# A change to a kernel

A Trainium2 kernel in Tile for eight cores. Each change is traced through the code before it is run; then its result is given, and at the end why.

## The inputs

From the reference program:

~~~python
D_MODEL = 1024
BATCH = 1
SEQ = 512
DEPTH = 1
D_RNN = D_MODEL
RNN_BLOCKS = 8
RNN_BLOCK_W = D_RNN // RNN_BLOCKS
CONV_RNN = 4
RG_LRU_C = 8.0
DIFF_HEADS = 4
DIFF_HEAD_DIM = 64
DIFF_QK = DIFF_HEADS * 2 * DIFF_HEAD_DIM
DIFF_WIDTH = DIFF_HEADS * 2 * DIFF_HEAD_DIM
FOX_HEADS = 8
FOX_HEAD_DIM = 64
FOX_WIDTH = FOX_HEADS * FOX_HEAD_DIM
N_BUCKETS = 32
MAX_EXACT = N_BUCKETS // 2
MAX_DISTANCE = 128
Q_BLOCK = 128
D_FF = ((8 * D_MODEL // 3 + 127) // 128) * 128
CONV_FFN = 3
N_BRANCH = 3
EPS = 1e-6
IN_WIDTHS = (D_RNN, D_RNN, DIFF_QK, DIFF_QK, DIFF_WIDTH, FOX_WIDTH, FOX_WIDTH, FOX_WIDTH, FOX_HEADS, N_BRANCH * D_MODEL)
N_IN = int(sum(IN_WIDTHS))
IN_SPLITS = tuple(int(v) for v in np.cumsum(IN_WIDTHS)[:-1])
kernel_name = "hybrid_rglru_diffattn_fox_gated_trunk"
~~~

The reference program's inputs, by name, type and shape, before any split over the cores:

~~~text
x: bfloat16 [1, 512, 1024]
norm1_g: bfloat16 [1, 1024]
w_in: bfloat16 [1, 1024, 8200]
rnn_conv_w: bfloat16 [1, 4, 1024]
rnn_conv_b: bfloat16 [1, 1024]
rg_w_r: bfloat16 [1, 8, 128, 128]
rg_b_r: bfloat16 [1, 1024]
rg_w_i: bfloat16 [1, 8, 128, 128]
rg_b_i: bfloat16 [1, 1024]
rg_a: bfloat16 [1, 1024]
diff_lq1: bfloat16 [1, 64]
diff_lk1: bfloat16 [1, 64]
diff_lq2: bfloat16 [1, 64]
diff_lk2: bfloat16 [1, 64]
diff_subln_g: bfloat16 [1, 128]
rel_bias: bfloat16 [32, 4]
fox_b_f: bfloat16 [1, 8]
gate_b: bfloat16 [1, 3, 1024]
w_br_rnn: bfloat16 [1, 1024, 1024]
w_br_diff: bfloat16 [1, 512, 1024]
w_br_fox: bfloat16 [1, 512, 1024]
w_out: bfloat16 [1, 1024, 1024]
norm2_g: bfloat16 [1, 1024]
ffn_up: bfloat16 [1, 1024, 5632]
ffn_conv_w: bfloat16 [1, 3, 5632]
ffn_conv_b: bfloat16 [1, 5632]
ffn_down: bfloat16 [1, 2816, 1024]
final_g: bfloat16 [1024]
~~~

## The kernel

This version passes the check below. Parts that the changes do not touch are left out, as marked.

~~~python
import math
import numpy as np
import ml_dtypes
import concourse.bass as bass
import concourse.tile as tile
from concourse import mybir
BF = mybir.dt.bfloat16
F32 = mybir.dt.float32
HF = mybir.dt.float16
A = mybir.AluOpType
AF = mybir.ActivationFunctionType
AX = mybir.AxisListType
C8 = ("core_a", "core_b", "hbm")
NEG = -1.0e30
def input_shard_spec():
    return {
        "rnn_conv_w": (None, None, C8),
        "rnn_conv_b": (None, C8),
        "rg_w_r": (None, C8, None, None),
        "rg_b_r": (None, C8),
        "rg_w_i": (None, C8, None, None),
        "rg_b_i": (None, C8),
# ... lines 23 to 34 left out
def _bucket(n):
    if n < 16:
        return n
    v = 16 + int(np.float32(np.log(np.float32(n) / np.float32(16.0))) / np.float32(math.log(8.0)) * np.float32(16.0))
    return min(v, 31)
def _consts():
    i = np.arange(128)
    ident = (i[:, None] == i[None, :]).astype(np.float32)
# ... lines 43 to 54 left out
def kernel(tc, ins, outs):
# ... lines 56 to 61 left out
    u_d = nc.dram_tensor("u_scratch", [1, 768], BF)
    NH = 2
    W = 512 // NH
    TH = 4 // NH
    LAM0 = 0.8 - 0.6 * math.exp(0.0)
    ROWS = [(0, 128), (128, 128), (256, 96)]
    with tc.sbuf_pool(name="const", bufs=1) as cp, tc.sbuf_pool(name="wts", bufs=1) as wp, \
# ... lines 69 to 71 left out
        x_t = [ap_.tile([128, 1024], BF, name=f"x_t{t}", tag=f"row{t}") for t in range(4)]
        xs = ins["x"][0].rearrange("(t p) c -> p t c", p=128)
        cpk = cp.tile([128, 4, 128], BF, name="cpk")
# ... lines 75 to 77 left out
        g1row = cp.tile([8, 128], BF, name="g1row")
        nc.gpsimd.dma_start(out=g1row[:], in_=ins["norm1_g"][0].rearrange("(a b) -> a b", b=128))
        relc = cp.tile([33, 1], BF, name="relc")
        nc.vector.memset(relc[32:33, :], NEG)
        nc.scalar.dma_start(out=relc[0:32, :], in_=ins["rel_bias"])
        oh_sb = cp.tile([33, 768], BF, name="oh_sb")
        nc.scalar.dma_start(out=oh_sb[:], in_=oh_d[:, :])
        NP = 14
        prow = cp.tile([NP, 128], BF, name="prow")
# ... lines 87 to 96 left out
        BUFS = {"mm": 2, "s": 2, "t": 2, "o": 2}
        def psum(tag, shape=(128, 512), dt=F32):
            return pp.tile(list(shape), dt, name=tag, tag=tag, bufs=BUFS[tag])
        def mm_ps(shape=(128, 512)):
            return psum("mm", shape)
        yr_all = [rp.tile([128, 8, 256], HF, name=f"yr_all{c}") for c in range(2)]
        yd_all = [rp.tile([128, 8, 128], HF, name=f"yd_all{c}") for c in range(2)]
        yf_all = [rp.tile([64, 8, 256], HF, name=f"yf_all{c}") for c in range(2)]
        m_all = [rp.tile([128, 8, W], BF, name=f"m_all{c}") for c in range(NH)]
        x1_all = [rp.tile([128, 8, W], BF, name=f"x1_all{c}") for c in range(NH)]
        ss_all = [rp.tile([128, 8, TH], F32, name=f"ss_all{c}") for c in range(NH)]
        h_all = [[rp.tile([128, 8, W], BF, name=f"h_all{c}_{j}") for j in range(3)] for c in range(NH)]
        x2_all = [rp.tile([128, 8, TH * 130], BF, name=f"x2_all{c}") for c in range(NH)]
        shared = [*yr_all, *yd_all, *yf_all, *m_all, *x1_all, *ss_all, *[t for l in h_all for t in l], *x2_all]
        with tc.collective(replica_groups=[list(range(8))], shared_outs=[t[:] for t in shared], sems=NH * 10) as cc:
            sem_i = [0]
            def ag(dst, src, pat="R p f -> S p R f"):
                k = sem_i[0]
                sem_i[0] += 1
                inc = cc.remote_dma_broadcast_einops(dst, src, remote_sem=cc.sems[k], repeat=pat)
                cc.wait_inc(cc.sems[k], inc, acquire=[dst])
            ident, anti, maskn, tri = (cpk[:, i, :] for i in range(4))
            w_in = ins["w_in"][0]
            def wslice(dst, src, off, n):
                nc.sync.dma_start(out=dst, in_=src[:, bass.ds(off, n)].rearrange("(k p) c -> p k c", p=128))
            def wtile(name, n=128, tag=None):
                return wp.tile([128, 8, n], BF, name=name, tag=tag or name)
            ident16 = cp.tile([128, 128], HF, name="ident16")
            onesb = cp.tile([128, 128], BF, name="onesb")
            nc.vector.memset(onesb[:], 1.0)
            wz = ap_.tile([128, 512], BF, name="wz", tag="kT")
            nc.vector.memset(wz[:], 0.0)
            mhalf = cp.tile([128, 8], F32, name="mhalf")
            nc.vector.memset(mhalf[:], -0.5)
            onesf = cp.tile([128, 128], F32, name="onesf")
            nc.vector.memset(onesf[:], 1.0)
            ccol = ap_.tile([128, 4, 128], HF, name="ccol")
            nc.vector.memset(ccol[:], 0.0)
            qz = [ap_.tile([128, 256], HF, name=f"qz{c}") for c in range(2)]
            for c in range(2):
                nc.vector.memset(qz[c][:], 0.0)
            xp = ap_.tile([128, 515], HF, name="xp")
            nc.vector.memset(xp[:, 0:3], 0.0)
            qaug = ap_.tile([128, 512], HF, name="qaug")
            kaug = ap_.tile([128, 512], HF, name="kaug")
            nc.vector.memset(qaug[:], 0.0)
            nc.vector.tensor_copy(ident16[:], ident)
            ident16 = ident16[:]
            for i in range(11):
                wps = psum("o", (128, 512))
                nc.tensor.matmul(wps[:], lhsT=onesb[:], rhs=wz[:], start=True, stop=True)
            u_sb = cp.tile([1, 768], BF, name="u_sb")
            ups_u = []
            for lo, n in ((0, 512), (512, 256)):
                ups_ = psum("o", (1, n))
                nc.tensor.matmul(ups_[:], lhsT=relc[:], rhs=oh_sb[:, lo:lo + n], start=True, stop=True)
                ups_u.append((lo, n, ups_))
            for lo, n, ups_ in ups_u:
                nc.scalar.activation(u_sb[:, lo:lo + n], ups_[:], AF.Copy)
            w_xr, w_v, w_dk, w_dq, w_fqk, w_gr = wtile("w_xr"), wtile("w_v", 193), wtile("w_dk"), wtile("w_dq"), wtile("w_fqk"), wtile("w_gr")
            w_g = wp.tile([128, 8, 3, 128], BF, name="w_g")
            wslice(w_xr[:], w_in, pid * 128, 128)
            wr = wp.tile([128, 2, 128], BF, name="wr")
            nc.sync.dma_start(out=wr[:, 0, :], in_=ins["rg_w_r"][0, 0])
            nc.sync.dma_start(out=wr[:, 1, :], in_=ins["rg_w_i"][0, 0])
            wslice(w_dk[:], w_in, (pid // 2) * 128 + 2560, 128)
            nc.sync.dma_start(out=u_d[:, :], in_=u_sb[:])
            wslice(w_dq[:], w_in, (pid // 2) * 128 + 2048, 128)
            wslice(w_v[:, :, 0:128], w_in, (pid // 2) * 128 + 3072, 128)
            hank = cp.tile([128, 512], BF, name="hank")
# ... lines 167 to 170 left out
            bf_c = cp.tile([128, 1], BF, name="bf_c")
# ... lines 172 to 175 left out
            fprow = cp.tile([4, 2, 352], BF, name="fprow")
            nc.sync.dma_start(out=fprow[0:3], in_=ins["ffn_conv_w"][0].rearrange("j (g c) -> j g c", g=2)[:, :, bass.ds(pid * 352, 352)])
            nc.sync.dma_start(out=fprow[3:4], in_=ins["ffn_conv_b"].rearrange("j (g c) -> j g c", g=2)[:, :, bass.ds(pid * 352, 352)])
            for b in range(3):
                wslice(w_g[:, :, b, :], w_in, pid * 128 + (5128 + 1024 * b), 128)
            gps = psum("t", (128, 8), BF)
            nc.tensor.transpose(gps[:], g1row[:], ident[0:8, 0:8])
            g1 = cp.tile([128, 8], F32, name="g1")
            nc.vector.tensor_copy(g1[:], gps[:])
            ss = ap_.tile([128, 4], F32, name="ss")
            rstd = ap_.tile([128, 4], F32, name="rstd")
            diag = ap_.tile([128, 4, 128], HF, name="diag")
            hT = ap_.tile([128, 8, 512], HF, name="hT")
            for t in range(4):
                junk = ap_.tile([128, 1024], BF, name="junk", tag="av" if t % 2 == 0 else "a2")
                if t % 2 == 0:
                    nc.scalar.activation(junk[:], x_t[t][:], AF.Square, scale=1.0 / 32, accum_out=ss[:, t:t + 1])
                else:
                    nc.vector.scalar_tensor_tensor(junk[:], x_t[t][:], 1.0 / 1024, x_t[t][:], A.mult, A.mult, accum_out=ss[:, t:t + 1])
                    h2 = slice(t - 1, t + 1)
                    nc.vector.tensor_scalar(ss[:, h2], ss[:, h2], 1e-6, None, A.add)
                    nc.gpsimd.tensor_tensor(rstd[:, h2], ss[:, h2], mhalf[:, 0:2], A.pow)
            for t in range(4):
                nc.vector.tensor_scalar(diag[:, t, :], ident, rstd[:, t:t + 1], None, A.mult)
            for hh_ in range(2):
                for kp, tag in enumerate(("mm", "s", "mm", "s")):
                    ps = psum(tag, (128, 2, 256))
                    for k2 in range(2):
                        kd = kp * 2 + k2
                        for t2 in range(2):
                            t = 2 * hh_ + t2
                            nc.tensor.matmul(ps[:, k2, t2 * 128:(t2 + 1) * 128], lhsT=x_t[t][:, kd * 128:(kd + 1) * 128], rhs=diag[:, t, :], start=True, stop=True)
                    for k2 in range(2):
                        kd = kp * 2 + k2
# ... lines 210 to 214 left out
            lqk = cp.tile([128, 4, 64], BF, name="lqk")
            for i, n in enumerate(("diff_lq1", "diff_lk1", "diff_lq2", "diff_lk2")):
                nc.gpsimd.dma_start(out=lqk[:, i, :], in_=ins[n].to_broadcast([128, 64]))
            nc.gpsimd.memset(qaug[64:65, :], -1.0)
            nc.gpsimd.memset(qaug[96:97, :], -1.0)
            trif = cp.tile([128, 128], F32, name="trif")
            nc.gpsimd.tensor_copy(trif[:], tri)
            ups = [ap_.tile([128, 2, 514], HF, name=f"up{j}") for j in range(3)]
            for u in ups:
                nc.gpsimd.memset(u[:, :, 0:2], 0.0)
            hhz = [ap_.tile([128, W], BF, name=f"hhz{c}") for c in range(NH)]
            for c in range(NH):
                nc.gpsimd.memset(hhz[c][:], 0.0)
            def proj(w, ps, ks=range(8), rhs=None):
                for kd in ks:
                    nc.tensor.matmul(ps, lhsT=w[:, kd, :], rhs=(hT[:, kd, :] if rhs is None else rhs(kd)), start=(kd == 0), stop=(kd == 7))
            pps = psum("t", (128, NP), BF)
            nc.tensor.transpose(pps[:], prow[:], ident[0:NP, 0:NP])
            pc = cp.tile([128, NP], F32, name="pc")
            nc.vector.tensor_copy(pc[:], pps[:])
            cw, cb, g2c, fgc = pc[:, 1:5], pc[:, 5:6], pc[:, 12:13], pc[:, 13:14]
            pch = cp.tile([128, 5], F32, name="pch")
            lnh = cp.tile([128, 1], F32, name="lnh")
            nc.gpsimd.memset(lnh[:], math.log(0.5))
            cdiag = cp.tile([128, 4, 128], HF, name="cdiag")
# ... lines 240 to 242 left out
            sgl = cp.tile([128, 1], F32, name="sgl")
            nc.vector.tensor_scalar(sgl[:], pc[:, 11:12], 1.0 - LAM0, None, A.mult)
            def ls_a(e, zz):
                nc.vector.scalar_tensor_tensor(e, zz, -1.0, zz, A.mult, A.min)
                nc.scalar.activation(e, e, AF.Exp)
            def ls_b(e):
                nc.scalar.activation(e, e, AF.Ln, bias=1.0)
            def ls_c(dst, e, zz):
                nc.vector.scalar_tensor_tensor(dst, zz, 0.0, e, A.min, A.subtract)
            lsa = cp.tile([128, 1], F32, name="lsa")
            lse1 = cp.tile([128, 1], F32, name="lse1")
# ... lines 254 to 256 left out
            sp4 = cp.tile([128, 2], F32, name="sp4")
# ... lines 258 to 262 left out
            kT = ap_.tile([128, 512], HF, name="kT", tag="kT")
# ... lines 264 to 269 left out
            xcb = ap_.tile([128, 512], HF, name="xcb")
# ... lines 271 to 278 left out
            for i in range(2):
                ps = mm_ps()
                nc.tensor.matmul(ps[:], lhsT=wr[:, i, :], rhs=xcb[:], start=True, stop=True)
                tt = ap_.tile([128, 512], F32, name=f"tgate{i}", tag=f"tgate{i}")
                nc.scalar.activation(tt[:], ps[:], AF.Tanh, scale=0.5, bias=pch[:, i:i + 1])
                tri_t.append(tt)
            tr, ti = tri_t
            av = ap_.tile([128, 512], F32, name="av", tag="av")
            a2 = ap_.tile([128, 512], F32, name="a2", tag="a2")
            def unit_s(L, score):
                s = psum("s", (128, L))
                score(s)
                nm = tp.tile([128, 1], F32, name="nm", bufs=4)
                nc.vector.tensor_reduce(nm[:], s[:], AX.X, A.max, negate=True)
                p = tp.tile([128, 512], HF, name="p", bufs=4)
                l = tp.tile([128, 1], F32, name="l", bufs=4)
                nc.scalar.activation(p[:, 0:L], s[:], AF.Exp, bias=nm[:], accum_out=l[:])
                return p, l
            def unit_r(u):
                rl = tp.tile([128, 1], F32, name="rl", bufs=4)
                nc.vector.reciprocal(rl[:], u[1][:])
                return u[0], rl
            def unit_t(L, p, rhs, dt, act):
# ... lines 302 to 307 left out
                pt = tp.tile([128, 512], HF, name="pt", bufs=3)
# ... lines 309 to 313 left out
            vv = ap_.tile([128, 4, 192], HF, name="vv")
            z = ap_.tile([128, 4], F32, name="z")
            def vproj(t):
                ps = mm_ps((128, 193))
                for kd in range(8):
                    nc.tensor.matmul(ps[:], lhsT=hT[:, kd, t * 128:(t + 1) * 128], rhs=w_v[:, kd, :], start=(kd == 0), stop=(kd == 7))
                nc.vector.tensor_copy(vv[:, t, :], ps[:, 0:192])
                nc.vector.tensor_scalar(z[:, t:t + 1], ps[:, 192:193], bf_c[:, 0:1], None, A.add)
            def d_s(a, c):
                L = 256 if a == 0 else 512
                off = 256 if a == 0 else 0
                def score(s):
                    nc.tensor.matmul(s[:], lhsT=qz[c][:, a * 128:(a + 1) * 128], rhs=kT[:, 0:L], start=True, stop=False)
                    nc.tensor.matmul(s[:], lhsT=anti, rhs=hank[:, off:off + L], start=False, stop=True)
                return unit_s(L, score)
            def d_t(a, u):
                return unit_t(256 if a == 0 else 512, u[0], ident16, HF, False)
            def pv(o, pt, vcols, nb, swap=False):
                for b in range(nb):
                    x_, y_ = pt[:, b * 128:(b + 1) * 128], vv[:, b, vcols]
                    nc.tensor.matmul(o, lhsT=y_ if swap else x_, rhs=x_ if swap else y_, start=(b == 0), stop=(b == nb - 1))
            yd = [ap_.tile([128, 128], HF, name=f"yd{c}") for c in range(2)]
            def d_pv1(a, u, pt):
                o = psum("o", (128, 128))
                pv(o[:], pt, slice(0, 128), 2 + 2 * a)
                rc = tp.tile([128, 1], F32, name="rc")
                nc.vector.tensor_tensor(rc[:], u[1][:], lam[:], A.mult)
                o1 = tp.tile([128, 128], F32, name="o1")
                nc.vector.tensor_scalar(o1[:], o[:], rc[:], None, A.mult)
                return o1
            def d_pv0(a, u, pt, o1):
                o = psum("o", (128, 128))
                pv(o[:], pt, slice(0, 128), 2 + 2 * a)
                od = tp.tile([128, 128], F32, name="od")
                nc.vector.scalar_tensor_tensor(od[:], o[:], u[1][:], o1[:], A.mult, A.subtract)
                return od
            def d_sq(od):
                sso = tp.tile([128, 1], F32, name="sso")
                oj = tp.tile([128, 128], F32, name="oj")
                nc.scalar.activation(oj[:], od[:], AF.Square, scale=1.0 / math.sqrt(128.0), accum_out=sso[:])
                return sso
            def d_rs(sso):
                nc.vector.tensor_scalar(sso[:], sso[:], 1e-6, None, A.add)
                rso = tp.tile([128, 1], F32, name="rso")
                nc.gpsimd.tensor_tensor(rso[:], sso[:], mhalf[:, 0:1], A.pow)
                return rso
            def d_on(od, rso):
                on = tp.tile([128, 128], HF, name="on")
                nc.vector.tensor_scalar(on[:], od[:], rso[:], None, A.mult)
                return on
            def d_out(a, on):
                tps = psum("t", (128, 128), HF)
                nc.tensor.transpose(tps[:], on[:], ident16)
                nc.vector.tensor_scalar(yd[a][:], tps[:], sgl[:], None, A.mult)
                ag(yd_all[a][:], yd[a][:])
            yf = [ap_.tile([64, 256], HF, name=f"yf{c}") for c in range(2)]
            def f_s(i):
                L = 128 * (i + 1)
                def score(s):
                    nc.tensor.matmul(s[:], lhsT=qaug[:, i * 128:(i + 1) * 128], rhs=kaug[:, 0:L], start=True, stop=False)
                    nc.tensor.matmul(s[:, L - 128:L], lhsT=ident, rhs=maskn, start=False, stop=True)
                return unit_s(L, score)
            def f_r(u):
                p, rl = unit_r(u)
                dg = tp.tile([128, 128], HF, name="dgf", bufs=2)
                nc.vector.tensor_scalar(dg[:], ident, rl[:], None, A.mult)
                return p, dg
            def f_t(i, u):
                return unit_t(128 * (i + 1), u[0], u[1][:], F32, True)
            def f_pv(i, pt):
                o = psum("o", (64, 128))
                pv(o[:], pt, slice(128, 192), i + 1, swap=True)
                nc.vector.tensor_copy(yf[i // 2][:, (i % 2) * 128:(i % 2 + 1) * 128], o[:])
                if i % 2 == 1:
                    ag(yf_all[i // 2][:], yf[i // 2][:])
            tg = [ap_.tile([128, 512], HF, name=f"tg{b}") for b in range(3)]
            def gate(b, c):
                cs = slice(c * W, (c + 1) * W)
                ps = mm_ps((128, W))
                proj(w_g[:, :, b, :], ps[:], rhs=lambda kd: hT[:, kd, cs])
                nc.scalar.activation(tg[b][:, cs], ps[:], AF.Tanh, scale=0.5, bias=pch[:, 2 + b:3 + b])
            hr = ap_.tile([128, 512], F32, name="hr")
            gx = ap_.tile([128, 512], F32, name="gx", tag="tgate0")
            gs = ap_.tile([128, 512], F32, name="gs", tag="tgate1")
            def rnn_proj(c):
                cs = slice(c * W, (c + 1) * W)
                ps = mm_ps((128, W))
                proj(w_gr, ps[:], rhs=lambda kd: hT[:, kd, cs])
                nc.scalar.activation(gx[:, cs], ps[:], AF.Copy)
                nc.scalar.activation(gs[:, cs], gx[:, cs], AF.Square, scale=math.sqrt(0.044715))
            def rnn_g1(c):
                cs = slice(c * W, (c + 1) * W)
                nc.vector.scalar_tensor_tensor(gs[:, cs], gs[:, cs], 1.0, gx[:, cs], A.add, A.mult)
            def rnn_tanh(c):
                cs = slice(c * W, (c + 1) * W)
                nc.scalar.activation(gs[:, cs], gs[:, cs], AF.Tanh, scale=math.sqrt(2.0 / math.pi))
            def rnn_scan(c):
                cs = slice(c * W, (c + 1) * W)
                nc.vector.tensor_tensor_scan(hr[:, cs], av[:, cs], ix[:, cs], 0.0 if c == 0 else hr[:, c * W - 1:c * W], A.mult, A.add)
            def rnn_out(c):
                cs = slice(c * W, (c + 1) * W)
                nc.vector.scalar_tensor_tensor(gs[:, cs], gs[:, cs], 1.0, gx[:, cs], A.add, A.mult)
                yr = ap_.tile([128, W], HF, name=f"yr{c}")
                nc.vector.scalar_tensor_tensor(yr[:], gs[:, cs], 0.5, hr[:, cs], A.mult, A.mult)
                ag(yr_all[c][:], yr[:])
            w_brd = wp.tile([128, 4, 128], BF, name="w_brd")
# ... lines 420 to 422 left out
            w_brf = wp.tile([64, 8, 128], BF, name="w_brf")
# ... lines 424 to 426 left out
            xo_sb = ap_.tile([128, 4, 128], BF, name="xo_sb")
            nc.sync.dma_start(out=xo_sb[:], in_=ins["x"][0][:, bass.ds(pid * 128, 128)].rearrange("(t p) c -> p t c", p=128))
            w_up = wp.tile([128, 8, 2, 352], BF, name="w_up")
            for g in range(2):
                wslice(w_up[:, :, g, :], ins["ffn_up"][0], pid * 352 + 2816 * g, 352)
            w_dn = wp.tile([128, 8, 3, 128], BF, name="w_dn")
# ... lines 433 to 435 left out
            xoT = ap_.tile([128, 512], BF, name="xoT")
            fpc = cp.tile([128, 6, 4], F32, name="fpc")
            fdiag = ap_.tile([128, 3, 3, 128], HF, name="fdiag")
            fgb = cp.tile([128, 128], F32, name="fgb")
            gd = cp.tile([128, 128], BF, name="gd")
            def prep_xo():
                tps = psum("t", (128, 512), BF)
                for t in range(4):
                    nc.tensor.transpose(tps[:, t * 128:(t + 1) * 128], xo_sb[:, t, :], ident)
                nc.vector.tensor_copy(xoT[:], tps[:])
            def prep_ffn():
                fps = psum("t", (128, 6, 4), BF)
                for g in range(2):
                    for j, (o_, n) in enumerate(ROWS):
                        nc.tensor.transpose(fps[0:n, g * 3 + j, :], fprow[:, g, o_:o_ + n], ident[0:4, 0:4])
                nc.gpsimd.memset(fpc[:], 0.0)
                for g in range(2):
                    nc.vector.tensor_copy(fpc[:, 3 * g:3 * g + 2, :], fps[:, 3 * g:3 * g + 2, :])
                    nc.vector.tensor_copy(fpc[0:96, 3 * g + 2, :], fps[0:96, 3 * g + 2, :])
                for j in range(3):
                    for i in range(3):
                        nc.gpsimd.tensor_scalar(fdiag[:, j, i, :], ident, fpc[:, j, i:i + 1], None, A.mult)
            def prep_fg():
                nc.gpsimd.tensor_scalar(gd[:], ident, fgc, None, A.mult)
            def prep_fgb():
                gps = psum("s", (128, 128))
                nc.tensor.matmul(gps[:], lhsT=onesb[:], rhs=gd[:], start=True, stop=True)
                nc.vector.tensor_copy(fgb[:], gps[:])
            ydv = [y[:].rearrange("p (h b) i -> p h b i", b=2) for y in yd_all]
            bm = {}
            def branches_a(c):
                cs = slice(c * W, (c + 1) * W)
                ps0 = mm_ps((128, W))
                for h in range(4):
                    nc.tensor.matmul(ps0[:], lhsT=w_brd[:, h, :], rhs=ydv[c][:, h], start=(h == 0), stop=(h == 3))
                m0 = ap_.tile([128, W], F32, name=f"m0_{c}", tag=f"mw0_{c}")
                nc.vector.scalar_tensor_tensor(m0[:], tg[1][:, cs], 1.0, ps0[:], A.add, A.mult)
                ps1 = mm_ps((128, W))
                for r in range(8):
                    nc.tensor.matmul(ps1[:], lhsT=w_brr[:, r, :], rhs=yr_all[c][:, r, :], start=(r == 0), stop=(r == 7))
                m1 = ap_.tile([128, W], F32, name=f"m1_{c}", tag=f"mw1_{c}")
                nc.vector.scalar_tensor_tensor(m1[:], tg[0][:, cs], 1.0, ps1[:], A.add, A.mult)
                nc.vector.tensor_tensor(m0[:], m0[:], m1[:], A.add)
                bm[c] = (m0, m1)
            def branches_b(c):
                cs = slice(c * W, (c + 1) * W)
                m0, m1 = bm[c]
                ps2 = mm_ps((128, W))
                for r in range(8):
                    nc.tensor.matmul(ps2[:], lhsT=w_brf[:, r, :], rhs=yf_all[c][:, r, :], start=(r == 0), stop=(r == 7))
                nc.vector.scalar_tensor_tensor(m1[:], tg[2][:, cs], 1.0, ps2[:], A.add, A.mult)
                mb = ap_.tile([128, W], BF, name=f"mb{c}")
                nc.vector.tensor_tensor(mb[:], m0[:], m1[:], A.add)
                ag(m_all[c][:], mb[:])
            x1n = ap_.tile([128, 4, 128], F32, name="x1n", tag="tgate0")
            x1_ = [None] * NH
            def x1_send(c):
                cs = slice(c * W, (c + 1) * W)
                ps = mm_ps((128, W))
                for r in range(8):
                    nc.tensor.matmul(ps[:], lhsT=w_o[:, r, :], rhs=m_all[c][:, r, :], start=(r == 0), stop=(r == 7))
                x1 = ap_.tile([128, W], F32, name=f"x1_{c}", tag=f"mw0_{c}")
                nc.vector.scalar_tensor_tensor(x1[:], ps[:], 0.5, xoT[:, cs], A.mult, A.add)
                x1b = ap_.tile([128, W], BF, name=f"x1b{c}")
                nc.vector.tensor_scalar(x1b[:], x1[:], g2c, None, A.mult)
                ag(x1_all[c][:], x1b[:])
                x1s = ap_.tile([128, W], HF, name=f"x1s{c}")
                nc.scalar.activation(x1s[:], x1[:], AF.Square)
                x1_[c] = x1
                return x1s
            def ss_send(c, x1s):
                sps = psum("o", (128, TH))
                for t in range(TH):
                    nc.tensor.matmul(sps[:, t:t + 1], lhsT=x1s[:, t * 128:(t + 1) * 128], rhs=onesb[:, 0:1], start=True, stop=True)
                ssp = ap_.tile([128, TH], F32, name=f"ssp{c}")
                nc.vector.tensor_copy(ssp[:], sps[:])
                ag(ss_all[c][:], ssp[:])
            x1h_ = [None] * NH
            def x1_half(c):
                x1h_[c] = ap_.tile([128, W], HF, name=f"x1h{c}")
                nc.gpsimd.tensor_copy(x1h_[c][:], x1_[c][:])
            def x1_nat(c):
                x1h = x1h_[c]
                tps = psum("t", (128, W), HF)
                for t in range(TH):
                    nc.tensor.transpose(tps[:, t * 128:(t + 1) * 128], x1h[:, t * 128:(t + 1) * 128], ident16)
                nc.scalar.activation(x1n[:, c * TH:(c + 1) * TH, :].rearrange("p t c -> p (t c)"), tps[:], AF.Copy)
            rsb = [None] * NH
            dgs = [None] * NH
            def rstd2_a(c):
                ss2 = ap_.tile([128, TH], F32, name=f"ss2_{c}")
                nc.vector.tensor_reduce(ss2[:], ss_all[c][:].rearrange("p r t -> p t r"), AX.X, A.add)
                nc.vector.tensor_scalar(ss2[:], ss2[:], 1.0 / 1024, 1e-6, A.mult, A.add)
                rs2 = ap_.tile([128, TH], F32, name=f"rs2_{c}")
                nc.gpsimd.tensor_tensor(rs2[:], ss2[:], mhalf[:, 0:TH], A.pow)
                dgs[c] = []
                for t in range(TH):
                    dg = tp.tile([128, 128], HF, name="dg", bufs=4)
                    nc.vector.tensor_scalar(dg[:], ident, rs2[:, t:t + 1], None, A.mult)
                    dgs[c].append(dg)
            def rstd2_b(c):
                rps = psum("o", (128, W))
                for t in range(TH):
                    nc.tensor.matmul(rps[:, t * 128:(t + 1) * 128], lhsT=onesb[:], rhs=dgs[c][t][:], start=True, stop=True)
                r_ = ap_.tile([128, W], F32, name=f"rsb{c}", tag=f"mw1_{c}")
                nc.scalar.activation(r_[:], rps[:], AF.Copy)
                rsb[c] = r_
            def up_mm(c, j, gs_=(0, 1), ps=None):
                o_, n = ROWS[j]
                ps = ps if ps is not None else mm_ps((128, 2, W))
                for g in gs_:
                    for kd in range(8):
                        nc.tensor.matmul(ps[0:n, g, :], lhsT=w_up[:, kd, g, o_:o_ + n], rhs=x1_all[c][:, kd, :], start=(kd == 0), stop=(kd == 7))
                return ps
            def up_evac(c, j, ps):
                n, b = ROWS[j][1], c * W
                nc.vector.tensor_tensor(ups[j][0:n, :, 2 + b:2 + b + W], ps[0:n], rsb[c][0:n, :].unsqueeze(1).to_broadcast([n, 2, W]), A.mult)
            def taps(c, j):
                n, b = ROWS[j][1], c * W
                u, k = ups[j], 3 + j
                uv = tp.tile([128, W], HF, name="uv", bufs=3)
                nc.scalar.activation(uv[0:n, :], u[0:n, 1, 2 + b:2 + b + W], AF.Identity, scale=fpc[0:n, k, 2:3], bias=fpc[0:n, k, 3:4])
                nc.vector.scalar_tensor_tensor(uv[0:n, :], u[0:n, 1, 1 + b:1 + b + W], fpc[0:n, k, 1:2], uv[0:n, :], A.mult, A.add)
                nc.vector.scalar_tensor_tensor(uv[0:n, :], u[0:n, 1, b:b + W], fpc[0:n, k, 0:1], uv[0:n, :], A.mult, A.add)
                return uv
            def conv(c, j):
                n, b = ROWS[j][1], c * W
                u = ups[j]
                cps_ = psum("s", (128, W))
                for i in range(3):
                    nc.tensor.matmul(cps_[0:n, :], lhsT=fdiag[0:n, j, i, 0:n], rhs=u[0:n, 0, b + i:b + i + W], start=(i == 0), stop=(i == 2))
                ug = tp.tile([128, W], HF, name="ug", bufs=3)
                nc.scalar.activation(ug[0:n, :], cps_[0:n, :], AF.Gelu_apprx_tanh, bias=fpc[0:n, j, 3:4])
                return ug
            def hsend(c, j, ug, uv):
                n = ROWS[j][1]
                hh = hhz[c] if n < 128 else ap_.tile([128, W], BF, name=f"hh{c}{j}")
                nc.vector.tensor_tensor(hh[0:n, :], ug[0:n, :], uv[0:n, :], A.mult)
                ag(h_all[c][j][:], hh[:])
            dps = [None] * NH
            def down(c, j):
                n = ROWS[j][1]
                if j == 0:
                    dps[c] = psum("t", (128, W))
                for t in range(TH):
                    for r in range(8):
                        nc.tensor.matmul(dps[c][:, t * 128:(t + 1) * 128], lhsT=h_all[c][j][0:n, r, t * 128:(t + 1) * 128], rhs=w_dn[0:n, r, j, :],
                                         start=(j == 0 and t == 0 and r == 0), stop=(j == 2 and r == 7), skip_group_check=True)
            def x2_send(c):
                x2 = ap_.tile([128, TH, 128], F32, name=f"x2_{c}", tag=f"mw0_{c}")
                nc.vector.tensor_tensor(x2[:].rearrange("p t c -> p (t c)"), dps[c][:], x1n[:, c * TH:(c + 1) * TH, :].rearrange("p t c -> p (t c)"), A.add)
                x2b = ap_.tile([128, TH * 130], BF, name=f"x2b{c}")
                nc.vector.tensor_tensor(x2b[:, 0:W].rearrange("p (t c) -> p t c", t=TH), x2[:], fgb[:].unsqueeze(1).to_broadcast([128, TH, 128]), A.mult)
                ss3 = ap_.tile([128, TH], F32, name=f"ss3_{c}")
                for t in range(TH):
                    j2 = tp.tile([128, 128], F32, name="j2", tag="oj")
                    nc.scalar.activation(j2[:], x2[:, t, :], AF.Square, scale=1.0 / 32, accum_out=ss3[:, t:t + 1])
                nc.vector.tensor_copy(x2b[:, W:W + TH], ss3[:])
                nc.vector.tensor_tensor(x2b[:, W + TH:W + 2 * TH], ss3[:], x2b[:, W:W + TH], A.subtract)
                ag(x2_all[c][:], x2b[:])
            def final(c):
                ss4 = ap_.tile([128, TH], F32, name=f"ss4_{c}")
                nc.vector.tensor_reduce(ss4[:], x2_all[c][:, :, W:W + 2 * TH].rearrange("p r (l t) -> p t r l", t=TH), AX.XY, A.add)
                nc.vector.tensor_scalar(ss4[:], ss4[:], 1e-6, None, A.add)
                rs4 = ap_.tile([128, TH], F32, name=f"rs4_{c}")
                nc.gpsimd.tensor_tensor(rs4[:], ss4[:], mhalf[:, 0:TH], A.pow)
                for t in range(TH):
                    of_ = ap_.tile([128, 8, 128], BF, name=f"of{c}{t}", tag=f"row{c * TH + t}")
                    src = x2_all[c][:, :, t * 128:(t + 1) * 128]
                    nc.vector.tensor_scalar(of_[:], src, rs4[:, t:t + 1], None, A.mult)
                    row = (c * TH + t) * 128
                    nc.sync.dma_start(out=out[0, row:row + 128, :], in_=of_[:].rearrange("p r c -> p (r c)"))
            lprod = cp.tile([128, 2, 64], F32, name="lprod")
            nc.vector.tensor_tensor(lprod[:], lqk[:, 0:4:2, :], lqk[:, 1:4:2, :], A.mult)
            lsum = cp.tile([128, 2], F32, name="lsum")
            nc.vector.tensor_reduce(lsum[:], lprod[:], AX.X, A.add)
            uA1 = d_s(0, 1)
            uA0 = d_s(0, 0)
            nc.scalar.activation(a2[:], tr[:], AF.Exp, scale=sp4[:, 1:2], bias=sp4[:, 1:2])
            nc.scalar.activation(av[:], tr[:], AF.Exp, scale=sp4[:, 0:1], bias=sp4[:, 0:1])
            lexp = cp.tile([128, 2], F32, name="lexp")
            nc.scalar.activation(lexp[:], lsum[:], AF.Exp)
            ix = ap_.tile([128, 512], F32, name="ix")
# ... lines 619 to 629 left out
            lsg = ap_.tile([128, 4], F32, name="lsg")
            lse4 = ap_.tile([128, 4], F32, name="lse4")
# ... lines 632 to 634 left out
            lam = cp.tile([128, 1], F32, name="lam")
# ... lines 636 to 640 left out
            ssA = d_sq(odA)
            nc.scalar.activation(a2[:], a2[:], AF.Exp, scale=0.5, bias=lnh[:])
            ps = mm_ps()
            proj(w_fqk, ps[:])
            nc.vector.tensor_scalar(qaug[0:64, :], ps[0:64, :], 0.125, None, A.mult)
            cps = psum("o", (128, 4))
            nc.tensor.matmul(cps[:], lhsT=trif[:], rhs=lsg[:], start=True, stop=False)
            for t in range(3):
                nc.tensor.matmul(cps[:, t + 1:4], lhsT=onesf[:], rhs=lsg[:, t:t + 1].to_broadcast([128, 3 - t]), start=False, stop=(t == 2))
            nc.vector.tensor_copy(ccol[:, :, 64:65], cps[:].unsqueeze(2))
            nc.vector.tensor_tensor(ccol[:, :, 96:97], cps[:].unsqueeze(2), ccol[:, :, 64:65], A.subtract)
            nc.vector.tensor_copy(kaug[0:64, :], ps[64:128, :])
            rnn_proj(0)
            gate(1, 0)
            cck = mm_ps()
            for t in range(4):
                nc.tensor.matmul(cck[:, t * 128:(t + 1) * 128], lhsT=ccol[:, t, :], rhs=ident16, start=True, stop=True)
            nc.scalar.activation(kaug[64:128, :], cck[64:128, :], AF.Copy)
            rsA = d_rs(ssA)
            nc.vector.tensor_tensor(ix[:], a2[:], ix[:], A.mult)
# ... lines 661 to 686 left out
            prep_xo()
            gate(1, 1)
# ... lines 689 to 692 left out
            rnn_out(1)
# ... lines 694 to 696 left out
            uF2 = f_r(uF2)
            uF3 = f_r(uF3)
            rsB = d_rs(ssB)
            branches_a(0)
# ... lines 701 to 703 left out
            branches_b(0)
# ... lines 705 to 707 left out
            gate(0, 1)
            gate(2, 1)
            prep_fgb()
            gdum = cp.tile([128, 1], F32, name="gdum")
            nc.scalar.activation(gdum[:], mhalf[:, 0:1], AF.Gelu_apprx_tanh)
            s0 = x1_send(0)
            ss_send(0, s0)
            x1_half(0)
            branches_a(1)
            branches_b(1)
            rstd2_a(0)
            x1_nat(0)
            u00 = up_mm(0, 0)
            rstd2_b(0)
            up_evac(0, 0, u00)
            v00 = taps(0, 0)
            s1 = x1_send(1)
            u01 = up_mm(0, 1, (0,))
            ss_send(1, s1)
            x1_half(1)
            up_mm(0, 1, (1,), u01)
            up_evac(0, 1, u01)
            g00 = conv(0, 0)
            v01 = taps(0, 1)
            hsend(0, 0, g00, v00)
            x1_nat(1)
            u02 = up_mm(0, 2)
            up_evac(0, 2, u02)
            g01 = conv(0, 1)
            rstd2_a(1)
            v02 = taps(0, 2)
            hsend(0, 1, g01, v01)
            u10 = up_mm(1, 0)
            rstd2_b(1)
            up_evac(1, 0, u10)
            g02 = conv(0, 2)
            v10 = taps(1, 0)
            hsend(0, 2, g02, v02)
            u11 = up_mm(1, 1)
            up_evac(1, 1, u11)
            g10 = conv(1, 0)
            v11 = taps(1, 1)
            hsend(1, 0, g10, v10)
            u12 = up_mm(1, 2)
            up_evac(1, 2, u12)
            g11 = conv(1, 1)
            v12 = taps(1, 2)
            hsend(1, 1, g11, v11)
            down(0, 0)
            g12 = conv(1, 2)
            hsend(1, 2, g12, v12)
            down(0, 1)
            down(0, 2)
            x2_send(0)
            down(1, 0)
            down(1, 1)
            down(1, 2)
            x2_send(1)
            final(0)
            final(1)
~~~

## The check

Each version is built for the chip and then run in the instruction-level simulator with its race detector on. The run must end, and the outputs must be finite and agree with the reference within bounds. A version can fail by a data race, a semaphore race, a deadlock, NaN or inf, wrong values, a read of memory that it has not written, or a refusal by the build. The simulator fills memory that was never written with NaN and refuses most reads of bytes that still belong to an earlier tile. Tile gives a tile its slot at its first write; tiles of one tag take their slots in the order in which the code first writes them, while other ready work may be reordered; a deadlock over slots is found when the kernel is built.

## Change 1, to the kernel above

~~~diff
--- before.py
+++ after.py
@@ -105,10 +105,10 @@
         m_all = [rp.tile([128, 8, W], BF, name=f"m_all{c}") for c in range(NH)]
         x1_all = [rp.tile([128, 8, W], BF, name=f"x1_all{c}") for c in range(NH)]
         ss_all = [rp.tile([128, 8, TH], F32, name=f"ss_all{c}") for c in range(NH)]
-        h_all = [[rp.tile([128, 8, W], BF, name=f"h_all{c}_{j}") for j in range(3)] for c in range(NH)]
-        x2_all = [rp.tile([128, 8, TH * 130], BF, name=f"x2_all{c}") for c in range(NH)]
+        h_all = [[rp.tile([ROWS[j][1], 8, W], BF, name=f"h_all{c}_{j}") for j in range(3)] for c in range(NH)]
+        x2_all = [rp.tile([128, 8, 130], BF, name=f"x2_all{t}") for t in range(4)]
         shared = [*yr_all, *yd_all, *yf_all, *m_all, *x1_all, *ss_all, *[t for l in h_all for t in l], *x2_all]
-        with tc.collective(replica_groups=[list(range(8))], shared_outs=[t[:] for t in shared], sems=NH * 10) as cc:
+        with tc.collective(replica_groups=[list(range(8))], shared_outs=[t[:] for t in shared], sems=NH * 9 + 4) as cc:
             sem_i = [0]
             def ag(dst, src, pat="R p f -> S p R f"):
                 k = sem_i[0]
@@ -142,7 +142,7 @@
             nc.vector.memset(qaug[:], 0.0)
             nc.vector.tensor_copy(ident16[:], ident)
             ident16 = ident16[:]
-            for i in range(11):
+            for i in range(5):
                 wps = psum("o", (128, 512))
                 nc.tensor.matmul(wps[:], lhsT=onesb[:], rhs=wz[:], start=True, stop=True)
             u_sb = cp.tile([1, 768], BF, name="u_sb")
@@ -151,8 +151,6 @@
                 ups_ = psum("o", (1, n))
                 nc.tensor.matmul(ups_[:], lhsT=relc[:], rhs=oh_sb[:, lo:lo + n], start=True, stop=True)
                 ups_u.append((lo, n, ups_))
-            for lo, n, ups_ in ups_u:
-                nc.scalar.activation(u_sb[:, lo:lo + n], ups_[:], AF.Copy)
             w_xr, w_v, w_dk, w_dq, w_fqk, w_gr = wtile("w_xr"), wtile("w_v", 193), wtile("w_dk"), wtile("w_dq"), wtile("w_fqk"), wtile("w_gr")
             w_g = wp.tile([128, 8, 3, 128], BF, name="w_g")
             wslice(w_xr[:], w_in, pid * 128, 128)
@@ -180,23 +178,29 @@
                 wslice(w_g[:, :, b, :], w_in, pid * 128 + (5128 + 1024 * b), 128)
             gps = psum("t", (128, 8), BF)
             nc.tensor.transpose(gps[:], g1row[:], ident[0:8, 0:8])
-            g1 = cp.tile([128, 8], F32, name="g1")
-            nc.vector.tensor_copy(g1[:], gps[:])
+            for i in range(6):
+                wps = psum("o", (128, 512))
+                nc.tensor.matmul(wps[:], lhsT=onesb[:], rhs=wz[:], start=True, stop=True)
             ss = ap_.tile([128, 4], F32, name="ss")
             rstd = ap_.tile([128, 4], F32, name="rstd")
             diag = ap_.tile([128, 4, 128], HF, name="diag")
             hT = ap_.tile([128, 8, 512], HF, name="hT")
+            ssb = ap_.tile([128, 4], F32, name="ssb")
+            junk = [ap_.tile([128, 1024], BF, name="junk", tag=f"a{k}") for k in ("v", "2")]
             for t in range(4):
-                junk = ap_.tile([128, 1024], BF, name="junk", tag="av" if t % 2 == 0 else "a2")
-                if t % 2 == 0:
-                    nc.scalar.activation(junk[:], x_t[t][:], AF.Square, scale=1.0 / 32, accum_out=ss[:, t:t + 1])
-                else:
-                    nc.vector.scalar_tensor_tensor(junk[:], x_t[t][:], 1.0 / 1024, x_t[t][:], A.mult, A.mult, accum_out=ss[:, t:t + 1])
+                nc.scalar.activation(junk[0][:, 0:512], x_t[t][:, 0:512], AF.Square, scale=1.0 / 32, accum_out=ss[:, t:t + 1])
+                nc.vector.scalar_tensor_tensor(junk[1][:, 0:512], x_t[t][:, 512:1024], 1.0 / 1024, x_t[t][:, 512:1024], A.mult, A.mult, accum_out=ssb[:, t:t + 1])
+                if t % 2 == 1:
                     h2 = slice(t - 1, t + 1)
-                    nc.vector.tensor_scalar(ss[:, h2], ss[:, h2], 1e-6, None, A.add)
+                    nc.vector.scalar_tensor_tensor(ss[:, h2], ss[:, h2], 1e-6, ssb[:, h2], A.add, A.add)
                     nc.gpsimd.tensor_tensor(rstd[:, h2], ss[:, h2], mhalf[:, 0:2], A.pow)
+                if t == 1:
+                    g1 = cp.tile([128, 8], F32, name="g1")
+                    nc.vector.tensor_copy(g1[:], gps[:])
             for t in range(4):
                 nc.vector.tensor_scalar(diag[:, t, :], ident, rstd[:, t:t + 1], None, A.mult)
+            for lo, n, ups_ in ups_u:
+                nc.scalar.activation(u_sb[:, lo:lo + n], ups_[:], AF.Copy)
             for hh_ in range(2):
                 for kp, tag in enumerate(("mm", "s", "mm", "s")):
                     ps = psum(tag, (128, 2, 256))
@@ -222,9 +226,6 @@
             ups = [ap_.tile([128, 2, 514], HF, name=f"up{j}") for j in range(3)]
             for u in ups:
                 nc.gpsimd.memset(u[:, :, 0:2], 0.0)
-            hhz = [ap_.tile([128, W], BF, name=f"hhz{c}") for c in range(NH)]
-            for c in range(NH):
-                nc.gpsimd.memset(hhz[c][:], 0.0)
             def proj(w, ps, ks=range(8), rhs=None):
                 for kd in ks:
                     nc.tensor.matmul(ps, lhsT=w[:, kd, :], rhs=(hT[:, kd, :] if rhs is None else rhs(kd)), start=(kd == 0), stop=(kd == 7))
@@ -277,7 +278,7 @@
             nc.vector.tensor_scalar(qz[1][64:128, :], ps[64:128, :], 0.125, None, A.mult)
             tri_t = []
             for i in range(2):
-                ps = mm_ps()
+                ps = psum("o")
                 nc.tensor.matmul(ps[:], lhsT=wr[:, i, :], rhs=xcb[:], start=True, stop=True)
                 tt = ap_.tile([128, 512], F32, name=f"tgate{i}", tag=f"tgate{i}")
                 nc.scalar.activation(tt[:], ps[:], AF.Tanh, scale=0.5, bias=pch[:, i:i + 1])
@@ -569,42 +570,39 @@
                 return ug
             def hsend(c, j, ug, uv):
                 n = ROWS[j][1]
-                hh = hhz[c] if n < 128 else ap_.tile([128, W], BF, name=f"hh{c}{j}")
-                nc.vector.tensor_tensor(hh[0:n, :], ug[0:n, :], uv[0:n, :], A.mult)
+                hh = ap_.tile([n, W], BF, name=f"hh{c}{j}")
+                nc.vector.tensor_tensor(hh[:], ug[0:n, :], uv[0:n, :], A.mult)
                 ag(h_all[c][j][:], hh[:])
             dps = [None] * NH
-            def down(c, j):
+            def down(c, j, ts=None):
                 n = ROWS[j][1]
                 if j == 0:
                     dps[c] = psum("t", (128, W))
-                for t in range(TH):
+                for t in (range(TH) if ts is None else ts):
                     for r in range(8):
-                        nc.tensor.matmul(dps[c][:, t * 128:(t + 1) * 128], lhsT=h_all[c][j][0:n, r, t * 128:(t + 1) * 128], rhs=w_dn[0:n, r, j, :],
+                        nc.tensor.matmul(dps[c][:, t * 128:(t + 1) * 128], lhsT=h_all[c][j][:, r, t * 128:(t + 1) * 128], rhs=w_dn[0:n, r, j, :],
                                          start=(j == 0 and t == 0 and r == 0), stop=(j == 2 and r == 7), skip_group_check=True)
-            def x2_send(c):
-                x2 = ap_.tile([128, TH, 128], F32, name=f"x2_{c}", tag=f"mw0_{c}")
-                nc.vector.tensor_tensor(x2[:].rearrange("p t c -> p (t c)"), dps[c][:], x1n[:, c * TH:(c + 1) * TH, :].rearrange("p t c -> p (t c)"), A.add)
-                x2b = ap_.tile([128, TH * 130], BF, name=f"x2b{c}")
-                nc.vector.tensor_tensor(x2b[:, 0:W].rearrange("p (t c) -> p t c", t=TH), x2[:], fgb[:].unsqueeze(1).to_broadcast([128, TH, 128]), A.mult)
-                ss3 = ap_.tile([128, TH], F32, name=f"ss3_{c}")
-                for t in range(TH):
-                    j2 = tp.tile([128, 128], F32, name="j2", tag="oj")
-                    nc.scalar.activation(j2[:], x2[:, t, :], AF.Square, scale=1.0 / 32, accum_out=ss3[:, t:t + 1])
-                nc.vector.tensor_copy(x2b[:, W:W + TH], ss3[:])
-                nc.vector.tensor_tensor(x2b[:, W + TH:W + 2 * TH], ss3[:], x2b[:, W:W + TH], A.subtract)
-                ag(x2_all[c][:], x2b[:])
-            def final(c):
-                ss4 = ap_.tile([128, TH], F32, name=f"ss4_{c}")
-                nc.vector.tensor_reduce(ss4[:], x2_all[c][:, :, W:W + 2 * TH].rearrange("p r (l t) -> p t r l", t=TH), AX.XY, A.add)
+            def x2_send(c, t):
+                g = c * TH + t
+                x2 = ap_.tile([128, 128], F32, name=f"x2_{g}", tag=f"x2_{g}")
+                nc.vector.tensor_tensor(x2[:], dps[c][:, t * 128:(t + 1) * 128], x1n[:, g, :], A.add)
+                x2b = ap_.tile([128, 130], BF, name=f"x2b{g}")
+                ss3 = ap_.tile([128, 1], F32, name=f"ss3_{g}")
+                j2 = tp.tile([128, 128], F32, name="j2", tag="oj")
+                nc.scalar.activation(j2[:], x2[:], AF.Square, scale=1.0 / 32, accum_out=ss3[:])
+                nc.vector.tensor_tensor(x2b[:, 0:128], x2[:], fgb[:], A.mult)
+                nc.vector.tensor_copy(x2b[:, 128:129], ss3[:])
+                nc.vector.tensor_tensor(x2b[:, 129:130], ss3[:], x2b[:, 128:129], A.subtract)
+                ag(x2_all[g][:], x2b[:])
+            def final(g):
+                ss4 = ap_.tile([128, 1], F32, name=f"ss4_{g}")
+                nc.vector.tensor_reduce(ss4[:], x2_all[g][:, :, 128:130], AX.XY, A.add)
                 nc.vector.tensor_scalar(ss4[:], ss4[:], 1e-6, None, A.add)
-                rs4 = ap_.tile([128, TH], F32, name=f"rs4_{c}")
-                nc.gpsimd.tensor_tensor(rs4[:], ss4[:], mhalf[:, 0:TH], A.pow)
-                for t in range(TH):
-                    of_ = ap_.tile([128, 8, 128], BF, name=f"of{c}{t}", tag=f"row{c * TH + t}")
-                    src = x2_all[c][:, :, t * 128:(t + 1) * 128]
-                    nc.vector.tensor_scalar(of_[:], src, rs4[:, t:t + 1], None, A.mult)
-                    row = (c * TH + t) * 128
-                    nc.sync.dma_start(out=out[0, row:row + 128, :], in_=of_[:].rearrange("p r c -> p (r c)"))
+                rs4 = ap_.tile([128, 1], F32, name=f"rs4_{g}")
+                nc.gpsimd.tensor_tensor(rs4[:], ss4[:], mhalf[:, 0:1], A.pow)
+                of_ = ap_.tile([128, 8, 128], BF, name=f"of{g}", tag=f"row{g}")
+                nc.vector.tensor_scalar(of_[:], x2_all[g][:, :, 0:128], rs4[:], None, A.mult)
+                nc.sync.dma_start(out=out[0, g * 128:(g + 1) * 128, :], in_=of_[:].rearrange("p r c -> p (r c)"))
             lprod = cp.tile([128, 2, 64], F32, name="lprod")
             nc.vector.tensor_tensor(lprod[:], lqk[:, 0:4:2, :], lqk[:, 1:4:2, :], A.mult)
             lsum = cp.tile([128, 2], F32, name="lsum")
@@ -643,6 +641,7 @@
             ps = mm_ps()
             proj(w_fqk, ps[:])
             nc.vector.tensor_scalar(qaug[0:64, :], ps[0:64, :], 0.125, None, A.mult)
+            rnn_proj(0)
             cps = psum("o", (128, 4))
             nc.tensor.matmul(cps[:], lhsT=trif[:], rhs=lsg[:], start=True, stop=False)
             for t in range(3):
@@ -650,7 +649,6 @@
             nc.vector.tensor_copy(ccol[:, :, 64:65], cps[:].unsqueeze(2))
             nc.vector.tensor_tensor(ccol[:, :, 96:97], cps[:].unsqueeze(2), ccol[:, :, 64:65], A.subtract)
             nc.vector.tensor_copy(kaug[0:64, :], ps[64:128, :])
-            rnn_proj(0)
             gate(1, 0)
             cck = mm_ps()
             for t in range(4):
@@ -684,36 +682,36 @@
             rnn_tanh(1)
             uB1 = unit_r(uB1)
             uB0 = unit_r(uB0)
-            prep_xo()
-            gate(1, 1)
+            gate(0, 1)
             ptB1 = d_t(1, uB1)
             ptB0 = d_t(1, uB0)
             uF2 = f_s(2)
             uF3 = f_s(3)
-            rnn_out(1)
             o1B = d_pv1(1, uB1, ptB1)
             odB = d_pv0(1, uB0, ptB0, o1B)
             ssB = d_sq(odB)
+            branches_a(0)
             uF2 = f_r(uF2)
             uF3 = f_r(uF3)
             rsB = d_rs(ssB)
-            branches_a(0)
+            branches_b(0)
+            rnn_out(1)
             ptF2 = f_t(2, uF2)
             ptF3 = f_t(3, uF3)
             onB = d_on(odB, rsB)
-            branches_b(0)
+            gate(1, 1)
             f_pv(2, ptF2)
             f_pv(3, ptF3)
             d_out(1, onB)
-            gate(0, 1)
+            prep_xo()
             gate(2, 1)
             prep_fgb()
             gdum = cp.tile([128, 1], F32, name="gdum")
             nc.scalar.activation(gdum[:], mhalf[:, 0:1], AF.Gelu_apprx_tanh)
             s0 = x1_send(0)
-            ss_send(0, s0)
             x1_half(0)
             branches_a(1)
+            ss_send(0, s0)
             branches_b(1)
             rstd2_a(0)
             x1_nat(0)
@@ -722,46 +720,50 @@
             up_evac(0, 0, u00)
             v00 = taps(0, 0)
             s1 = x1_send(1)
-            u01 = up_mm(0, 1, (0,))
+            u01 = up_mm(0, 1)
             ss_send(1, s1)
             x1_half(1)
-            up_mm(0, 1, (1,), u01)
             up_evac(0, 1, u01)
             g00 = conv(0, 0)
+            hsend(0, 0, g00, v00)
             v01 = taps(0, 1)
-            hsend(0, 0, g00, v00)
             x1_nat(1)
             u02 = up_mm(0, 2)
             up_evac(0, 2, u02)
             g01 = conv(0, 1)
+            hsend(0, 1, g01, v01)
             rstd2_a(1)
             v02 = taps(0, 2)
-            hsend(0, 1, g01, v01)
             u10 = up_mm(1, 0)
             rstd2_b(1)
+            g02 = conv(0, 2)
             up_evac(1, 0, u10)
-            g02 = conv(0, 2)
+            hsend(0, 2, g02, v02)
             v10 = taps(1, 0)
-            hsend(0, 2, g02, v02)
             u11 = up_mm(1, 1)
             up_evac(1, 1, u11)
             g10 = conv(1, 0)
+            hsend(1, 0, g10, v10)
             v11 = taps(1, 1)
-            hsend(1, 0, g10, v10)
             u12 = up_mm(1, 2)
             up_evac(1, 2, u12)
             g11 = conv(1, 1)
+            hsend(1, 1, g11, v11)
             v12 = taps(1, 2)
-            hsend(1, 1, g11, v11)
             down(0, 0)
             g12 = conv(1, 2)
             hsend(1, 2, g12, v12)
             down(0, 1)
             down(0, 2)
-            x2_send(0)
+            x2_send(0, 0)
+            x2_send(0, 1)
             down(1, 0)
             down(1, 1)
-            down(1, 2)
-            x2_send(1)
             final(0)
+            down(1, 2, (0,))
+            x2_send(1, 0)
+            down(1, 2, (1,))
             final(1)
+            x2_send(1, 1)
+            final(2)
+            final(3)
~~~

### Trace

1. The hunks, in the diff's order.
 - `h_all` takes `ROWS[j][1]` partitions, `x2_all` becomes four `[128, 8, 130]` tiles, and `sems` becomes `NH * 9 + 4`.
 - The warm-up loop on PSUM tag "o" goes from 11 to 5 trips.
 - The two `nc.scalar.activation(u_sb[...], ups_[:], AF.Copy)` leave their place after the `ups_` matmuls.
 - Six warm-up matmuls on "o" follow the `g1row` transpose. The square sums split over `ss` and `ssb`, with two `junk` tiles (tags "av", "a2"). `g1` moves into `t == 1`. The `u_sb` activations reappear after the `diag` loop.
 - `hhz` and its memsets go.
 - The `tgate` matmuls use tag "o" instead of "mm".
 - `hsend`, `down`, `x2_send` and `final` become per-tile forms.
 - `rnn_proj(0)`, gates, branches, `prep_xo` and `rnn_out(1)` move. The tail interleaves `down(1, 2, (0,))` with the sends.

2. Semaphores. `ag` takes one index per call. yr 2, yd 2, yf 2, m 2, x1 2 and ss 2 make 12; h makes 6; x2 makes 4. The total is 22, and `NH * 9 + 4` is 22. Before the change it was 12 + 6 + 2 = 20 = `NH * 10`. The indices run 0 to 21, each used once, so no wait can be met by another transfer's increment.

3. Shapes of the h path. For j = 2, `hh` is `[96, 256]` and `h_all[c][2]` is `[96, 8, 256]`. `ag` copies the whole of `hh`, which `tensor_tensor(hh[:], ug[0:n, :], uv[0:n, :])` writes in full. `down` reads `h_all[c][j][:, r, ...]` on 96 partitions against `w_dn[0:96, ...]`, so the contraction sizes match. The zeroed rows 96 to 127 of `hhz` were there only because 128 partitions were sent; no reader of `hhz` is left.

4. The move of the `u_sb` activations. Who writes `u_sb` before its first read? After the change the printed order is: `u_sb = cp.tile([1, 768], ...)`; the two `ups_` matmuls; the weight tiles; `wslice(w_xr...)`; the two `wr` DMAs; `wslice(w_dk...)`; then `nc.sync.dma_start(out=u_d[:, :], in_=u_sb[:])`. That DMA lies between two hunks and is unchanged.
 The only printed writes, for `lo, n` = (0, 512) and (512, 256), now stand after the `diag` loop, well below that DMA. No other printed line writes `u_sb`, and all lines from its allocation to this DMA are printed.

5. Could the dependency tracking restore the order? Dependencies come from the access history in the order the code issues the instructions. At the DMA the history of `u_sb` holds no write, so there is no read-after-write edge to wait on. The later activations see an earlier read, so at most they wait for the DMA: a write-after-read edge in the wrong direction. A slot comes at the first write, and at this read there has been none. Any reordering must keep that edge, so no schedule gives the DMA the 768 values. All 1536 bytes read are unwritten. The suspicion stands.

6. Consequence. `u_d` would receive never-written bytes. `hank` is loaded in the partly omitted lines that follow, so its exact source is not printed; the failure does not need it, since the DMA itself is the read.

7. The slots of tag "o" with the move. It has two slots. Five `wps`, then `ups_` 0 and 1, hold both slots when the six new `wps` arrive. The sixth warm-up matmul needs `ups_` 0 released by its activation, which stands later in the code. That activation depends on the `ups_` matmul (already issued) and on the DMA that reads `u_sb`, and, in the code's order on ScalarE, follows the four Squares, which need only `x_t`. None of these needs a later PE instruction, and the `gps` transpose precedes the new matmuls. By itself this forms no circle.

8. Square sums. ScalarE writes `junk[0]` and `ss`; VectorE writes `junk[1]` and `ssb`. Columns t-1 and t of both are written before the combining `scalar_tensor_tensor` at t = 1 and t = 3. Scale 1/32 squared is 1/1024, so the halves add up to the mean. `g1` is written at t = 1, ahead of the hT loop. Later tiles `av` and `a2` use the tags after `junk`. This closes.

9. `down` split. For c = 1, `start` is true only at j = 0, t = 0, r = 0. The Trainium skill's PSUM page states that such a matmul clears the bits of the whole 2 KiB bank on the quadrants written, and that later matmuls overwrite where the bit is clear. So columns 128:256 begin by overwriting at t = 1 and then accumulate. `x2_send(1, 0)` reads columns 0:128 while `down(1, 2, (1,))` writes the same bank; Tile serialises a same-bank pair of two engines, so no collision follows.

10. `x2_send` and `final`. `x2b` columns 0:128, 128 and 129 are all written before `ag`. `final(g)` reduces `[128, 8, 2]` into `[128, 1]`, and `pow` on GpSimd has SBUF operands only. `final(0)` to `final(3)` each follow their send. `x2_all` stays at 8320 bytes per partition; the four `x2` tiles add 2 KiB, which is small.

11. The moved gates. `branches_a(1)` needs `tg[1]` and `tg[0]` for half 1: `gate(0, 1)` and `gate(1, 1)` both precede it, and `rnn_out(1)` does too. `gate(2, 1)` precedes `branches_b(1)`. `prep_xo()` precedes `x1_send(0)`, the first reader of `xoT`. Half 0's gates and sends are partly in omitted lines. For `rnn_proj(0)`, its "mm" slot is the second beside the `w_fqk` result, and the next "mm" request, `gate(1, 0)`, follows the `kaug` copy that frees the first.

12. Weighing. One fault was found and it is certain on every schedule: the DMA into `u_d` reads `u_sb` before the only instructions that write it. It lies early in the kernel, ahead of every other changed region. The forecast is a read of memory that was never written. A builder that rejects a tile read without a slot, or NaN seen downstream, would be other faces of the same fault.

Verdict before the run: it reads memory that it has not written, or goes out of bounds (chance of passing: 4 in 100).

### Result

The version read memory that it had not written, or went out of bounds.

~~~text
concourse.bass_interp.WorkerFailure: Worker process crashed during simulation: 1 (exit code 1), 2 (exit code 1), 3 (exit code 1), 4 (exit code 1), 5 (exit code 1), 6 (exit code 1), 7 (exit code 1), 8 (exit code 1)
Worker 1 raised RuntimeError: Attempt to read data for sbuf tensor u_sb_204 (id: 48) accessed memory that's uninitialized
(The other workers' errors are in this exception's `raised`, and on stderr.)
~~~

## Trying a fix

Step 4 found it: the uninitialized `u_sb` of the message is the source of the DMA into `u_d`. Both activations must precede that DMA. Moving the DMA down instead would likely put it behind the left-out load of `hank` from `u_d`.

~~~diff
--- before.py
+++ after.py
@@ -159,4 +159,6 @@
             nc.sync.dma_start(out=wr[:, 1, :], in_=ins["rg_w_i"][0, 0])
             wslice(w_dk[:], w_in, (pid // 2) * 128 + 2560, 128)
+            for lo, n, ups_ in ups_u:
+                nc.scalar.activation(u_sb[:, lo:lo + n], ups_[:], AF.Copy)
             nc.sync.dma_start(out=u_d[:, :], in_=u_sb[:])
             wslice(w_dq[:], w_in, (pid // 2) * 128 + 2048, 128)
@@ -200,6 +202,4 @@
             for t in range(4):
                 nc.vector.tensor_scalar(diag[:, t, :], ident, rstd[:, t:t + 1], None, A.mult)
-            for lo, n, ups_ in ups_u:
-                nc.scalar.activation(u_sb[:, lo:lo + n], ups_[:], AF.Copy)
             for hh_ in range(2):
                 for kp, tag in enumerate(("mm", "s", "mm", "s")):
~~~

The two activations write columns 0:512 and 512:768 ahead of the DMA, so it waits for all 768 values. They also release both slots of tag "o" before the six new warm-up matmuls ask for one. The 22 semaphores match the 22 sends, and the space grows by about 2 KiB. What remains is a second fault that the early crash hid, in the per-tile tail, the 96-partition sends or a left-out line. Chance of passing: 88 in 100.

The patched version passed the check.

The run confirms that the patch cures the fault; the patched version was not run on a chip. It gives up one part of the change: both `u_sb` activations again come ahead of the four Squares in code order. Delaying the DMA along with the load of `hank` might have kept that part, but the tie of `hank` to `u_d` is a guess at left-out lines. No run tested another hunk alone.

## Why change 1 failed

Tile takes dependencies from a tile's access history in code order, so a read waits only for writes issued before it, and the check refuses this DMA's read of unwritten memory. Before the change, the activations stood right after the `ups_` matmuls, and that order protected the unchanged DMA. A chip would be harmed too: nothing orders the copy after the activations, so `u_d` would receive whatever bytes `u_sb` held (not run).

The trace in hindsight. The trace's forecast was right. Steps 4 and 5 decided it and hold: the printed order of the DMA and the activations, then the direction of the dependency. Step 6 left the source of `hank` open because it lies in left-out lines; the outcome did not need it.

Recounted: 12 + 6 + 4 = 22 semaphores against `NH * 9 + 4` = 22; 768 × 2 = 1536 bytes; 4 × 8 × 130 × 2 = 8320 bytes; four `x2` tiles of 512 bytes make 2 KiB. All agree.

One remark in step 12 is false by the printed diff: the DMA is not ahead of every other changed region, since the hunks on `h_all`, `x2_all` and `sems` and on the first warm-up loop stand above it; the verdict did not rest on this. The code that steps 8 to 11 examine is kept in the patched version, which passed. The order that step 7 weighs is not: with the activations back above the six new warm-up matmuls, both slots of tag "o" are released earlier in the code, so this pass does not test that step's argument.

To carry over. When a change moves the instructions that write a tile further down, find every reader of that tile left between the old place and the new, DMAs included: Tile orders a read only behind writes that the code issued before it.
